# A change to a kernel

A Trainium2 kernel in Tile for eight cores. Each change is traced through the code before it is run; then its result is given, and at the end why.

## The inputs

From the reference program:

~~~python
D_MODEL = 1024
BATCH = 1
SEQ = 512
DEPTH = 2
CHUNK = 64
N_MIXERS = 2
FOX_HEADS = 16
FOX_HEAD_DIM = D_MODEL // FOX_HEADS
FOX_Q_BLOCK = 128
FOX_IN = 3 * D_MODEL + FOX_HEADS
GLA_HEADS = 4
GLA_KEY_DIM = D_MODEL // 2
GLA_VAL_DIM = D_MODEL
GLA_DK = GLA_KEY_DIM // GLA_HEADS
GLA_DV = GLA_VAL_DIM // GLA_HEADS
GLA_GATE_RANK = 16
GLA_GATE_TAU = 16.0
GLA_IN = 2 * GLA_KEY_DIM + GLA_VAL_DIM + GLA_GATE_RANK + GLA_VAL_DIM
D_FF = 4 * D_MODEL
EPS = 1e-6
N_FOX_LAYERS = (DEPTH + 1) // 2
N_GLA_LAYERS = DEPTH // 2
kernel_name = 'fox_gla_hybrid_trunk'
_drawn_inputs = setup_float32
def setup_float32(seed: int = 0) -> dict:
    key = jax.random.key(0)
    ks = jax.random.split(key, 14)
    D = D_MODEL
    nrm = jax.random.normal
    x = nrm(ks[0], (BATCH, SEQ, D), jnp.float32)
    fox_w_in = nrm(ks[1], (N_FOX_LAYERS, D, FOX_IN), jnp.float32) * D ** -0.5
    fox_b_f = jax.random.uniform(ks[2], (N_FOX_LAYERS, FOX_HEADS), jnp.float32, 0.0, 3.0)
    fox_w_out = nrm(ks[3], (N_FOX_LAYERS, D, D), jnp.float32) * D ** -0.5
    gla_w_in = nrm(ks[4], (N_GLA_LAYERS, D, GLA_IN), jnp.float32) * D ** -0.5
    gla_w_gate_up = nrm(ks[5], (N_GLA_LAYERS, GLA_GATE_RANK, GLA_KEY_DIM), jnp.float32) * GLA_GATE_RANK ** -0.5
    gla_b_gate = 0.1 * nrm(ks[6], (N_GLA_LAYERS, GLA_KEY_DIM), jnp.float32)
    gla_norm_g = 1.0 + 0.05 * nrm(ks[7], (N_GLA_LAYERS, GLA_DV), jnp.float32)
    gla_w_out = nrm(ks[8], (N_GLA_LAYERS, GLA_VAL_DIM, D), jnp.float32) * GLA_VAL_DIM ** -0.5
    mlp_w_up = nrm(ks[9], (DEPTH, D, D_FF), jnp.float32) * D ** -0.5
    mlp_w_down = nrm(ks[10], (DEPTH, D_FF, D), jnp.float32) * D_FF ** -0.5
    norm_mix_g = 1.0 + 0.05 * nrm(ks[11], (DEPTH, D), jnp.float32)
    norm_mlp_g = 1.0 + 0.05 * nrm(ks[12], (DEPTH, D), jnp.float32)
    norm_final_g = 1.0 + 0.05 * nrm(ks[13], (D,), jnp.float32)
    return {'x': x, 'fox_w_in': fox_w_in, 'fox_b_f': fox_b_f, 'fox_w_out': fox_w_out,
            'gla_w_in': gla_w_in, 'gla_w_gate_up': gla_w_gate_up, 'gla_b_gate': gla_b_gate,
            'gla_norm_g': gla_norm_g, 'gla_w_out': gla_w_out,
            'mlp_w_up': mlp_w_up, 'mlp_w_down': mlp_w_down,
            'norm_mix_g': norm_mix_g, 'norm_mlp_g': norm_mlp_g, 'norm_final_g': norm_final_g}
def setup_float32(seed=0):
    import zlib
    import numpy as np
    out = dict(_drawn_inputs(seed))
    spreads = {}
    factors = {'gla_b_gate': 2.983, 'gla_norm_g': 3.142}
    for name, (base, spread) in spreads.items():
        noise = np.random.default_rng([zlib.crc32(name.encode()), seed]).standard_normal(out[name].shape)
        drawn = base * np.exp(spread * noise) if base else spread * noise
        out[name] = __import__('jax').numpy.asarray(drawn.astype(out[name].dtype))
    for name, factor in factors.items():
        out[name] = (out[name] * factor).astype(out[name].dtype)
    return out
def setup_inputs():
    return {k: jnp.asarray(v).astype(jnp.bfloat16) for k, v in setup_float32(0).items()}
~~~

## The kernel

This version passes the check below. Lines that stand in the diff are not repeated here, as marked.

~~~python
import numpy as np
from concourse import mybir
import concourse.bass as bass
AF = mybir.ActivationFunctionType
OP = mybir.AluOpType
AX = mybir.AxisListType
BF = mybir.dt.bfloat16
F32 = mybir.dt.float32
U16 = mybir.dt.uint16
D = 1024
KT = 8
NCH = 4
T = 128
TC = 16
EPS = 1e-6
NEG = -1.0e30
ALL = ("core_a", "core_b", "hbm")
def input_shard_spec():
    return {
        "fox_b_f": (None, ALL),
        "fox_w_out": (None, ALL, None),
        "gla_w_gate_up": (None, None, ("core_a", "core_b")),
        "gla_b_gate": (None, ("core_a", "core_b")),
        "gla_norm_g": (None, "hbm"),
        "gla_w_out": (None, ALL, None),
        "mlp_w_up": (None, None, ALL),
        "mlp_w_down": (None, ALL, None),
    }
def _const_table():
    p = np.arange(128)[:, None]
    f = np.arange(128)[None, :]
    ident = (p == f).astype(np.float32)
    mqk = np.where(f <= p, 0.0, NEG).astype(np.float32)
    mkq = np.where(p <= f, 0.0, NEG).astype(np.float32)
    gmask = ((f >= p) & (f // 64 == p // 64)).astype(np.float32)
    pair = ((p % 16 == f % 16) & (p // 32 == f // 32)).astype(np.float32)
    rst = np.broadcast_to((f % 64 != 0).astype(np.float32), (128, 128))
    stack = (p % 16 == np.arange(16)[None, :]).astype(np.float32)
    nm = np.zeros((128, 2), np.float32)
    for b in (64, 96):
        nm[b + 1, 0] = -1.0
# ... lines 42 to 52 stand in the diff
    NA = 146
    sb = tc.sbuf_pool(name="sb", bufs=1)
    wk = tc.sbuf_pool(name="wk", bufs=2)
    pmm = tc.psum_pool(name="pmm", bufs=2)
    pout = tc.psum_pool(name="pout", bufs=2)
    pred = tc.psum_pool(name="pred", bufs=1)
    patt = tc.psum_pool(name="patt", bufs=3)
    with sb as sb, wk as wk, pmm as pmm, pout as pout, pred as pred, patt as patt:
# ... lines 61 to 237 stand in the diff
                return parts[b, c]
# ... lines 239 to 282 stand in the diff
                dve.scalar_tensor_tensor(t1[R, :], hi[R, :], nm1[R, :], cn[R, :], OP.mult, OP.add)
                mid = wk.tile([128, T], BF, name="fmid")
                dve.tensor_copy(mid[R, :], t1[R, :])
# ... lines 286 to 302 stand in the diff
                    for kt in range(c + 1):
                        ks = slice(kt * T, (kt + 1) * T)
# ... lines 305 to 313 stand in the diff
                den = wk.tile([128, T], F32, name="den")
# ... lines 315 to 384 stand in the diff
                dve.tensor_copy(kz[c][64:128, 1, :], pk[64:128, :])
# ... lines 386 to 436 stand in the diff
~~~

## The check

Each version is built for the chip and then run in the instruction-level simulator with its race detector on. The run must end, and the outputs must be finite and agree with the reference within bounds. A version can fail by a data race, a semaphore race, a deadlock, NaN or inf, wrong values, a read of memory that it has not written, or a refusal by the build. The simulator fills memory that was never written with NaN and refuses most reads of bytes that still belong to an earlier tile. Tile gives a tile its slot at its first write; tiles of one tag take their slots in the order in which the code first writes them, while other ready work may be reordered; a deadlock over slots is found when the kernel is built.

## Change 1, to the kernel above

~~~diff
--- before.py
+++ after.py
@@ -42,11 +42,39 @@
         nm[b + 2, 0] = -1.0
         nm[b + 2, 1] = -1.0
     return np.concatenate([ident, stack, nm, mqk, mkq, gmask, pair, rst], axis=1)
+class _Streams:
+    def __init__(self):
+        self.t = 0.0
+        self.flags = set()
+        self.live = []
+    def add(self, gen, prio, start=0.0):
+        self.live.append([start, prio, None, gen])
+    def run(self):
+        while self.live:
+            ok = [s for s in self.live if s[2] is None or s[2] in self.flags]
+            assert ok, "streams wait for each other"
+            ready = [s for s in ok if s[0] <= self.t]
+            if not ready:
+                self.t = min(s[0] for s in ok)
+                continue
+            s = min(ready, key=lambda q: q[1])
+            try:
+                cost, delay, prio, need = next(s[3])
+            except StopIteration:
+                self.live.remove(s)
+                continue
+            self.t += cost
+            s[0], s[1], s[2] = self.t + delay, prio, need
 def kernel(tc, ins, outs):
     nc = tc.nc
+    ET = mybir.EngineType
+    with tc.manual_schedule(engines={ET.PE, ET.Activation, ET.DVE, ET.Pool, ET.SP}):
+        _body(tc, nc, ins, outs)
+def _body(tc, nc, ins, outs):
     out = outs[0]
     x = ins["x"]
-    pe, dve, act, sp = nc.tensor, nc.vector, nc.scalar, nc.sync
+    pe, dve, act, sp, pool = nc.tensor, nc.vector, nc.scalar, nc.sync, nc.gpsimd
+    SYNC = mybir.DependencyInfo(mybir.DependencyClass.Sync, mybir.DependencyReason.DATA)
     tab = _const_table()
     NTAB = tab.shape[1]
     tab_d = nc.inline_tensor(np.ascontiguousarray(tab), name="ctab")
@@ -61,177 +89,205 @@
         pid = sp.partition_id()
         xs = sb.tile([64, D], BF, name="xs")
         for c in range(NCH):
-            sp.dma_start(out=xs[c * 16:(c + 1) * 16, :],
-                         in_=x[0, bass.ds(pid * TC + c * T, TC), :])
+            sp.dma_start(out=xs[c * TC:(c + 1) * TC, :], in_=x[0, bass.ds(pid * TC + c * T, TC), :])
+        act.preload_act_table_set("natural_log_exp_and_others")
         ctab = sb.tile([128, NTAB], F32, name="ctab_sb")
         act.dma_start(out=ctab[:, 0:NA], in_=tab_d[:, 0:NA])
-        gl = sb.tile([128, 128], BF, name="gl")
-        nc.gpsimd.memset(gl[:], 0.0)
+        gl = sb.tile([41, 128], BF, name="gl")
         act.dma_start(out=gl[0:16, :], in_=ins["norm_mix_g"].rearrange("l (k p) -> (l k) p", p=128))
         act.dma_start(out=gl[16:32, :], in_=ins["norm_mlp_g"].rearrange("l (k p) -> (l k) p", p=128))
         act.dma_start(out=gl[32:40, :], in_=ins["norm_final_g"].rearrange("(k p) -> k p", p=128))
         act.dma_start(out=gl[40:41, :], in_=ins["gla_norm_g"][:, :])
         bf2 = sb.tile([1, 2], BF, name="bf2")
         act.dma_start(out=bf2[:], in_=ins["fox_b_f"][:, :])
-        bfr = sb.tile([1, 128], BF, name="bfr")
-        nc.gpsimd.memset(bfr[:], 0.0)
-        for h, b in ((0, 64), (1, 96)):
-            nc.gpsimd.tensor_copy(bfr[:, b:b + 3], bf2[:, h:h + 1].to_broadcast([1, 3]))
         wi = ins["fox_w_in"]
+        wfr = sb.tile([128, KT, 2], BF, name="wfr")
+        sp.dma_start(out=wfr[:], in_=wi[0, :, bass.ds(pid * 2 + 3 * D, 2)].rearrange("(k p) c -> p k c", p=128))
         wfq = sb.tile([128, KT, 3, 128], BF, name="wfq")
         for j in range(3):
             sp.dma_start(out=wfq[:, :, j, :],
                          in_=wi[0, :, bass.ds(pid * 128 + j * D, 128)].rearrange("(k p) c -> p k c", p=128))
-        wfr = sb.tile([128, KT, 2], BF, name="wfr")
-        sp.dma_start(out=wfr[:], in_=wi[0, :, bass.ds(pid * 2 + 3 * D, 2)].rearrange("(k p) c -> p k c", p=128))
         act.dma_start(out=ctab[:, NA:], in_=tab_d[:, NA:])
+        paced = []
+        def load(dst, src):
+            d = sp.dma_start(out=dst, in_=src)
+            if len(paced) >= 2:
+                tc.add_manual_dep(d.ins, paced[-2].ins.name, SYNC, reason="pace the weight loads")
+            paced.append(d)
         wfo = sb.tile([128, D], BF, name="wfo")
-        sp.dma_start(out=wfo[:], in_=ins["fox_w_out"][0, :, :])
+        load(wfo[:], ins["fox_w_out"][0, :, :])
         wup, wdn = [], []
         for l in range(2):
             wup.append(sb.tile([128, KT, 512], BF, name=f"wup{l}"))
             wdn.append(sb.tile([128, 4, D], BF, name=f"wdn{l}"))
         def load_mlp(l):
-            sp.dma_start(out=wup[l][:], in_=ins["mlp_w_up"][l, :, :].rearrange("(k p) c -> p k c", p=128))
-            sp.dma_start(out=wdn[l][:], in_=ins["mlp_w_down"][l, :, :].rearrange("(k p) c -> p k c", p=128))
+            u = ins["mlp_w_up"][l, :, :].rearrange("(k p) c -> p k c", p=128)
+            d = ins["mlp_w_down"][l, :, :].rearrange("(k p) c -> p k c", p=128)
+            for q in range(2):
+                load(wup[l][:, q * 4:(q + 1) * 4, :], u[:, q * 4:(q + 1) * 4, :])
+            for q in range(2):
+                load(wdn[l][:, q * 2:(q + 1) * 2, :], d[:, q * 2:(q + 1) * 2, :])
         load_mlp(0)
         gi = ins["gla_w_in"]
-        head = pid // 2
+        headi = pid // 2
         wg = sb.tile([128, KT, 4, 128], BF, name="wg")
-        for j, off in enumerate([head * 128, head * 128 + 512, pid * 128 + 2064, pid * 128 + 1024]):
-            sp.dma_start(out=wg[:, :, j, :], in_=gi[0, :, bass.ds(off, 128)].rearrange("(k p) c -> p k c", p=128))
         wz = sb.tile([128, KT, 128], BF, name="wz")
-        nc.gpsimd.memset(wz[:], 0.0)
-        sp.dma_start(out=wz[:, :, 0:16], in_=gi[0, :, 2048:2064].rearrange("(k p) c -> p k c", p=128))
         gu = sb.tile([128, 128], BF, name="gu")
-        nc.gpsimd.memset(gu[:], 0.0)
-        sp.dma_start(out=gu[0:16, :], in_=ins["gla_w_gate_up"][0, :, :])
-        sp.dma_start(out=gu[32:33, :], in_=ins["gla_b_gate"][:, :])
         wgo = sb.tile([128, D], BF, name="wgo")
-        sp.dma_start(out=wgo[:], in_=ins["gla_w_out"][0, :, :])
-        load_mlp(1)
+        F = lambda a: a.bitcast(F32)
         ident = sb.tile([128, 128], BF, name="ident")
-        dve.tensor_copy(ident[:], ctab[:, 0:128])
         stack = sb.tile([128, 16], BF, name="stack")
-        dve.tensor_copy(stack[:], ctab[:, 128:144])
         nm1 = ctab[:, 144:145]
         nm2 = ctab[:, 145:146]
         mqk = sb.tile([128, 128], BF, name="mqk")
         mkq = sb.tile([128, 128], BF, name="mkq")
         gmask = sb.tile([128, 128], U16, name="gmask")
-        nc.gpsimd.tensor_copy(mqk[:], ctab[:, NA:NA + 128])
-        nc.gpsimd.tensor_copy(mkq[:], ctab[:, NA + 128:NA + 256])
-        nc.gpsimd.tensor_copy(gmask[:], ctab[:, NA + 256:NA + 384])
         pairm = sb.tile([128, 128], BF, name="pairm")
-        nc.gpsimd.tensor_copy(pairm[:], ctab[:, NA + 384:NA + 512])
         rst = ctab[:, NA + 512:NA + 640]
         onesb = sb.tile([128, 128], BF, name="onesb")
-        dve.memset(onesb[:], 1.0)
         onesf = sb.tile([128, 128], F32, name="onesf")
-        nc.gpsimd.memset(onesf[:], 1.0)
         epst = sb.tile([128, 1], F32, name="epst")
-        dve.memset(epst[:], EPS)
         wfp = sb.tile([128, KT, 128], BF, name="wfp")
-        nc.gpsimd.memset(wfp[:], 0.0)
-        for h, b in ((0, 64), (1, 96)):
-            nc.gpsimd.tensor_copy(wfp[:, :, b:b + 3], wfr[:, :, h:h + 1].to_broadcast([128, KT, 3]))
+        bfr = sb.tile([1, 128], BF, name="bfr")
         qa = [sb.tile([128, 512], BF, name=f"qa{h}") for h in range(2)]
         ka = [sb.tile([128, 512], BF, name=f"ka{h}") for h in range(2)]
-        for h, (cb, mb) in enumerate(((64, 96), (96, 64))):
-            nc.gpsimd.memset(qa[h][64:128, :], 0.0)
-            nc.gpsimd.memset(ka[h][64:128, :], 0.0)
-            nc.gpsimd.memset(qa[h][cb:cb + 3, :], 1.0)
-            nc.gpsimd.memset(ka[h][mb:mb + 1, :], 1.0)
         vx = [sb.tile([128, 3, 64], BF, name=f"vx{c}") for c in range(NCH)]
         mz = [sb.tile([128, 128], BF, name=f"mz{c}") for c in range(NCH)]
         at = [sb.tile([128, 128], BF, name=f"at{c}") for c in range(NCH)]
         kz = [sb.tile([128, 2, 128], BF, name=f"kz{c}") for c in range(NCH)]
         zt = [sb.tile([128, 128], BF, name=f"zt{c}") for c in range(NCH)]
-        for c in range(NCH):
-            nc.gpsimd.memset(vx[c][:, 1, :], 1.0)
-            nc.gpsimd.memset(mz[c][:], 0.0)
-            nc.gpsimd.memset(at[c][:], 0.0)
-            nc.gpsimd.memset(kz[c][:], 0.0)
-            nc.gpsimd.memset(zt[c][:], 0.0)
-            nc.gpsimd.memset(zt[c][32:33, :], 1.0)
+        gT = sb.tile([128, 42], F32, name="gT")
+        S = sb.tile([128, 128], F32, name="S")
+        pool.memset(onesb[:], 1.0)
+        pool.memset(epst[:], EPS)
+        pool.memset(bfr[:], 0.0)
+        pool.memset(F(wfp[:]), 0.0)
+        dve.memset(onesf[:], 1.0)
+        for h, (cb, mb) in enumerate(((64, 96), (96, 64))):
+            pool.memset(F(qa[h][64:128, :]), 0.0)
+            dve.memset(F(ka[h][64:128, :]), 0.0)
+        dve.tensor_copy(ident[:], ctab[:, 0:128])
+        dve.tensor_copy(stack[:], ctab[:, 128:144])
         hres = [sb.tile([128, KT, TC], F32, name=f"h{c}") for c in range(NCH)]
-        pgl = pred.tile([128, 128], BF, name="pgl", tag="red")
-        pe.transpose(pgl[:], gl[:], ident[:])
-        gT = sb.tile([128, 42], F32, name="gT")
-        dve.tensor_copy(gT[:, 0:41], pgl[:, 0:41])
-        pbf = pred.tile([128, 1], F32, name="pbf", tag="red")
-        pe.matmul(pbf[:], bfr[:], onesb[0:1, 0:1], start=True, stop=True)
-        dve.tensor_copy(gT[:, 41:42], pbf[:])
-        px = patt.tile([128, KT, 64], BF, name="px", tag="att")
-        for k in range(KT):
-            pe.transpose(px[:, k, :], xs[:, k * 128:(k + 1) * 128], ident[0:64, 0:64])
-        for c in range(NCH):
-            dve.tensor_copy(hres[c][:], px[:, :, c * TC:(c + 1) * TC])
         PW = 1026
         parts, recvs, mys, alls = {}, {}, {}, {}
         for b in range(4):
-            w = PW if b == 2 else D
-            for c in range(NCH):
-                recvs[b, c] = sb.tile([128, w], BF, name=f"recv{b}{c}")
+            for c in range(NCH):
+                recvs[b, c] = recvs[0, c] if b == 3 else sb.tile([128, PW if b == 2 else D], BF, name=f"recv{b}{c}")
         for b in range(5):
             for c in range(NCH):
                 mys[b, c] = sb.tile([128, KT, TC], BF, name=f"my{b}{c}")
                 alls[b, c] = sb.tile([128, 8, 128] if b == 4 else [128, 8, KT, TC], BF, name=f"all{b}{c}")
-        so = [t[:] for t in recvs.values()] + [t[:] for t in alls.values()]
+        so = [t[:] for (b, c), t in recvs.items() if b < 3] + [t[:] for t in alls.values()]
         GCOL = {0: 0, 1: 16, 2: 8, 3: 24, 4: 32}
         with tc.collective(replica_groups=[list(range(8))], shared_outs=so, sems=36) as cc:
             sems = list(cc.sems)
-            def norm_gather(b, c):
-                h = hres[c]
-                hg = wk.tile([128, KT, TC], F32, name="hg")
-                sq = wk.tile([128, KT, TC], BF, name="sq")
-                act.activation(sq[:], h[:], AF.Square)
-                g0 = GCOL[b]
-                dve.tensor_tensor(hg[:], h[:], gT[:, g0:g0 + 8].unsqueeze(2).to_broadcast([128, KT, TC]), OP.mult)
-                ps = pred.tile([128, TC], F32, name="pss", tag="red")
-                for k in range(KT):
-                    pe.matmul(ps[:], onesb[:], sq[:, k, :], start=(k == 0), stop=(k == KT - 1))
-                ln = wk.tile([128, TC], F32, name="ln")
-                act.activation(ln[:], ps[:], AF.Ln, bias=epst[:], scale=1.0 / D)
-                rs = wk.tile([128, TC], F32, name="rs")
-                act.activation(rs[:], ln[:], AF.Exp, scale=-0.5)
-                dve.tensor_tensor(mys[b, c][:], hg[:], rs[:].unsqueeze(1).to_broadcast([128, KT, TC]), OP.mult)
+            st = _Streams()
+            MM = 0.068
+            def gather(b, c, src, pat="R p k t -> S p R k t"):
                 s = sems.pop(0)
-                if b == 4:
-                    pf = pred.tile([128, 128], BF, name="pf", tag="red")
-                    pe.transpose(pf[:], mys[b, c][:].rearrange("p k t -> p (k t)"), ident[:])
-                    ft = wk.tile([128, 128], BF, name="ft")
-                    dve.tensor_copy(ft[:], pf[:])
-                    inc = cc.remote_dma_broadcast_einops(alls[b, c][:], ft[:], remote_sem=s,
-                                                         repeat="R q p -> S q R p")
-                else:
-                    inc = cc.remote_dma_broadcast_einops(alls[b, c][:], mys[b, c][:], remote_sem=s,
-                                                         repeat="R p k t -> S p R k t")
+                inc = cc.remote_dma_broadcast_einops(alls[b, c][:], src, remote_sem=s, repeat=pat)
                 cc.wait_inc(s, inc, acquire=[alls[b, c][:]])
-            def boundary(b, c):
+            pgl = pred.tile([128, 41], BF, name="pgl", tag="red")
+            pe.transpose(pgl[:], gl[:], ident[0:41, 0:41])
+            dve.tensor_copy(gT[:, 0:41], pgl[:])
+            px = patt.tile([128, KT, 64], BF, name="px", tag="att")
+            for k in range(KT):
+                pe.transpose(px[:, k, :], xs[:, k * 128:(k + 1) * 128], ident[0:64, 0:64])
+            sq0 = sb.tile([128, KT, 64], BF, name="sq0")
+            act.activation(sq0[:], px[:], AF.Square)
+            hg0 = sb.tile([128, KT, 64], F32, name="hg0")
+            dve.tensor_tensor(hg0[:], px[:], gT[:, 0:8].unsqueeze(2).to_broadcast([128, KT, 64]), OP.mult)
+            ps0 = pred.tile([128, 64], F32, name="ps0", tag="red")
+            for k in range(KT):
+                pe.matmul(ps0[:], onesb[:], sq0[:, k, :], start=(k == 0), stop=(k == KT - 1))
+            rs0 = sb.tile([128, 64], F32, name="rs0")
+            act.activation(rs0[:], ps0[:], AF.Ln, bias=epst[:], scale=1.0 / D)
+            act.activation(rs0[:], rs0[:], AF.Exp, scale=-0.5)
+            for c in range(NCH):
+                cs = slice(c * TC, (c + 1) * TC)
+                dve.tensor_tensor(mys[0, c][:], hg0[:, :, cs], rs0[:, cs].unsqueeze(1).to_broadcast([128, KT, TC]),
+                                  OP.mult)
+                gather(0, c, mys[0, c][:])
+            for h, (cb, mb) in enumerate(((64, 96), (96, 64))):
+                dve.memset(qa[h][cb:cb + 3, :], 1.0)
+                dve.memset(ka[h][mb:mb + 1, :], 1.0)
+                dve.tensor_copy(wfp[:, :, cb:cb + 3], wfr[:, :, h:h + 1].to_broadcast([128, KT, 3]))
+                dve.tensor_copy(bfr[:, cb:cb + 3], bf2[:, h:h + 1].to_broadcast([1, 3]))
+            pbf = pred.tile([128, 1], F32, name="pbf", tag="red")
+            pe.matmul(pbf[:], bfr[:], onesb[0:1, 0:1], start=True, stop=True)
+            dve.tensor_copy(gT[:, 41:42], pbf[:])
+            act.copy(mqk[:], ctab[:, NA:NA + 128])
+            act.copy(mkq[:], ctab[:, NA + 128:NA + 256])
+            for c in range(NCH):
+                pool.memset(vx[c][:, 1, :], 1.0)
+                pool.memset(F(mz[c][:]), 0.0)
+            for c in range(NCH):
+                act.copy(hres[c][:], px[:, :, c * TC:(c + 1) * TC])
+            pool.memset(F(wz[:]), 0.0)
+            pool.memset(F(gu[:]), 0.0)
+            for c in range(NCH):
+                pool.memset(F(at[c][:]), 0.0)
+                pool.memset(F(kz[c][:]), 0.0)
+                pool.memset(F(zt[c][:]), 0.0)
+                pool.memset(zt[c][32:33, :], 1.0)
+            pool.tensor_copy(gmask[:], ctab[:, NA + 256:NA + 384])
+            pool.tensor_copy(pairm[:], ctab[:, NA + 384:NA + 512])
+            for j, off in enumerate([headi * 128, headi * 128 + 512, pid * 128 + 2064, pid * 128 + 1024]):
+                load(wg[:, :, j, :], gi[0, :, bass.ds(off, 128)].rearrange("(k p) c -> p k c", p=128))
+            load(wz[:, :, 0:16], gi[0, :, 2048:2064].rearrange("(k p) c -> p k c", p=128))
+            load(gu[0:16, :], ins["gla_w_gate_up"][0, :, :])
+            load(gu[32:33, :], ins["gla_b_gate"][:, :])
+            load(wgo[:], ins["gla_w_out"][0, :, :])
+            load_mlp(1)
+            def boundary(b, c, nprio):
                 s = sems.pop(0)
-                inc = cc.remote_dma_broadcast_einops(recvs[b, c][:], parts[b, c][:, 0:(PW if b == 2 else D)], remote_sem=s,
-                                                     rearrange="R (S t) e -> S (R t) e")
+                inc = cc.remote_dma_broadcast_einops(recvs[b, c][:], parts[b, c][:, 0:(PW if b == 2 else D)],
+                                                     remote_sem=s, rearrange="R (S t) e -> S (R t) e")
                 cc.wait_inc(s, inc, acquire=[recvs[b, c][:]])
                 rv = recvs[b, c]
+                yield 0.0, 2.8, (-1, c), None
+                sk = stack[:]
                 if b == 2:
                     pq = pred.tile([128, 1], F32, name="pq", tag="red")
                     for j in range(2):
                         pe.matmul(pq[:], pairm[:], rv[:, D + j:D + j + 1], start=(j == 0), stop=(j == 1))
                     l1 = wk.tile([128, 1], F32, name="l1")
                     act.activation(l1[:], pq[:], AF.Ln, bias=epst[:], scale=1.0 / 256)
-                    r1 = wk.tile([128, 1], F32, name="r1")
-                    act.activation(r1[:], l1[:], AF.Exp, scale=-0.5)
-                    st = wk.tile([128, TC], BF, name="st")
-                    dve.tensor_scalar(st[:], stack[:], r1[:], None, OP.mult)
-                    st = st[:]
+                    act.activation(l1[:], l1[:], AF.Exp, scale=-0.5)
+                    sk = wk.tile([128, TC], BF, name="sk", bufs=4)
+                    dve.tensor_scalar(sk[:], stack[:], l1[:], None, OP.mult)
+                    sk = sk[:]
+                    yield 0.05, 1.2, (-1, c), None
+                pr = pred.tile([128, KT, TC], F32, name="pr", tag="red")
+                for k in range(KT):
+                    pe.matmul(pr[:, k, :], rv[:, k * 128:(k + 1) * 128], sk, start=True, stop=True)
+                h = hres[c]
+                dve.tensor_tensor(h[:], pr[:], h[:], OP.add)
+                sq = wk.tile([128, KT, TC], BF, name="sq", bufs=4)
+                dve.tensor_tensor(sq[:], h[:], h[:], OP.mult)
+                hg = wk.tile([128, KT, TC], F32, name="hg", bufs=4)
+                g0 = GCOL[b + 1]
+                dve.tensor_tensor(hg[:], h[:], gT[:, g0:g0 + 8].unsqueeze(2).to_broadcast([128, KT, TC]), OP.mult)
+                yield 0.3, 0.8, (-1, c), None
+                ps = pred.tile([128, TC], F32, name="pss", tag="red")
+                for k in range(KT):
+                    pe.matmul(ps[:], onesb[:], sq[:, k, :], start=(k == 0), stop=(k == KT - 1))
+                rs = wk.tile([128, TC], F32, name="rs")
+                act.activation(rs[:], ps[:], AF.Ln, bias=epst[:], scale=1.0 / D)
+                act.activation(rs[:], rs[:], AF.Exp, scale=-0.5)
+                my = mys[b + 1, c]
+                dve.tensor_tensor(my[:], hg[:], rs[:].unsqueeze(1).to_broadcast([128, KT, TC]), OP.mult)
+                if b == 3:
+                    yield 0.3, 1.2, (-1, c), None
+                    pf = pred.tile([128, 128], BF, name="pf", tag="red")
+                    pe.transpose(pf[:], my[:].rearrange("p k t -> p (k t)"), ident[:])
+                    ft = wk.tile([128, 128], BF, name="ft", bufs=4)
+                    dve.tensor_copy(ft[:], pf[:])
+                    gather(4, c, ft[:], "R q p -> S q R p")
                 else:
-                    st = stack[:]
-                pr = pred.tile([128, KT, TC], F32, name="pr", tag="red")
-                for k in range(KT):
-                    pe.matmul(pr[:, k, :], rv[:, k * 128:(k + 1) * 128], st, start=True, stop=True)
-                dve.tensor_tensor(hres[c][:], pr[:], hres[c][:], OP.add)
-                norm_gather(b + 1, c)
+                    gather(b + 1, c, my[:])
+                    yield 0.3, 3.2, nprio, None
             def new_part(b, c):
                 if (b, c) not in parts:
                     parts[b, c] = sb.tile([128, PW], BF, name="part", bufs=5)
@@ -239,44 +295,33 @@
             def out_proj(b, c, lhs, w):
                 pt = new_part(b, c)
                 n = len(lhs)
-                for hf in range(2):
-                    po = pout.tile([128, 512], F32, name="po", tag="po")
-                    for f in range(n):
-                        pe.matmul(po[:], lhs[f], w(f, hf), start=(f == 0), stop=(f == n - 1))
-                    if hf == 0:
-                        act.copy(pt[:, 0:512], po[:])
-                    else:
-                        dve.tensor_copy(pt[:, 512:1024], po[:])
-            cprev = [None]
+                po = [pout.tile([128, 512], F32, name="po", tag="po") for _ in range(2)]
+                for f0 in range(0, n, 2):
+                    for hf in range(2):
+                        for f in range(f0, min(n, f0 + 2)):
+                            pe.matmul(po[hf][:], lhs[f], w(f, hf), start=(f == 0), stop=(f == n - 1))
+                act.copy(pt[:, 0:512], po[0][:])
+                dve.tensor_copy(pt[:, 512:1024], po[1][:])
+            cprev = {}
             def fox(c):
+                P = (0, c)
                 hn = alls[0, c]
                 cs = slice(c * T, (c + 1) * T)
-                pqk = pmm.tile([128, 4, T], F32, name="pqk", tag="mm")
-                for j, w in enumerate([lambda k: wfp[:, k, :], lambda k: wfq[:, k, 0, :], lambda k: wfq[:, k, 1, :],
-                                       lambda k: wfq[:, k, 2, :]]):
-                    for k in range(KT):
-                        pe.matmul(pqk[:, j, :], w(k), hn[:, :, k, :], start=(k == 0), stop=(k == KT - 1))
                 R = slice(64, 99)
+                pf = pmm.tile([128, T], F32, name="pff", tag="mm")
+                for k in range(KT):
+                    pe.matmul(pf[:], wfp[:, k, :], hn[:, :, k, :], start=(k == 0), stop=(k == KT - 1))
                 a = wk.tile([128, T], F32, name="fa")
-                act.activation(a[R, :], pqk[R, 0, :], AF.Abs, bias=gT[R, 41:42])
+                act.activation(a[R, :], pf[R, :], AF.Abs, bias=gT[R, 41:42])
                 mn = wk.tile([128, T], F32, name="fmn")
-                dve.tensor_scalar(mn[R, :], pqk[R, 0, :], gT[R, 41:42], 0.0, OP.add, OP.min)
+                dve.tensor_scalar(mn[R, :], pf[R, :], gT[R, 41:42], 0.0, OP.add, OP.min)
                 act.activation(a[R, :], a[R, :], AF.Exp, scale=-1.0)
                 act.activation(a[R, :], a[R, :], AF.Ln, bias=1.0)
                 dve.tensor_tensor(a[R, :], a[R, :], mn[R, :], OP.subtract)
-                cn = wk.tile([128, T], F32, name="fcn")
+                cn = wk.tile([128, T], F32, name="fcn", bufs=4)
                 dve.tensor_tensor_scan(cn[R, :], onesf[R, :], a[R, :],
-                                       0.0 if c == 0 else cprev[0][R, T - 1:T], OP.mult, OP.add)
-                cprev[0] = cn
-                act.mul(qa[0][0:64, cs], pqk[0:64, 1, :], 0.125)
-                act.mul(qa[1][0:64, cs], pqk[64:128, 1, :], 0.125)
-                dve.tensor_copy(ka[0][0:64, cs], pqk[0:64, 2, :])
-                dve.tensor_copy(ka[1][0:64, cs], pqk[64:128, 2, :])
-                vT = wk.tile([128, T], BF, name="vT")
-                act.copy(vT[:], pqk[:, 3, :])
-                pv = patt.tile([128, T], BF, name="pv", tag="att")
-                pe.transpose(pv[:], vT[:], ident[:])
-                dve.tensor_copy(vx[c][:, 0:3:2, :], pv[:].rearrange("p (h d) -> p h d", h=2))
+                                       0.0 if c == 0 else cprev[c - 1][R, T - 1:T], OP.mult, OP.add)
+                cprev[c] = cn
                 hi = wk.tile([128, T], BF, name="fhi")
                 dve.tensor_copy(hi[R, :], cn[R, :])
                 t1 = wk.tile([128, T], F32, name="ft1")
@@ -286,17 +331,36 @@
                 for h, b in ((0, 64), (1, 96)):
                     r = slice(b, b + 3)
                     dve.scalar_tensor_tensor(ka[h][r, cs], mid[r, :], nm2[r, :], t1[r, :], OP.mult, OP.add)
+                tf = st.t + 8 * MM + 4.0
+                yield 8 * MM, 0.0, P, None
+                pqk = pmm.tile([128, 3, T], F32, name="pqk", tag="mm")
+                for j in (2, 0, 1):
+                    for k in range(KT):
+                        pe.matmul(pqk[:, j, :], wfq[:, k, j, :], hn[:, :, k, :], start=(k == 0), stop=(k == KT - 1))
+                vT = wk.tile([128, T], BF, name="vT", bufs=4)
+                act.copy(vT[:], pqk[:, 2, :])
+                act.mul(qa[0][0:64, cs], pqk[0:64, 0, :], 0.125)
+                dve.tensor_copy(ka[0][0:64, cs], pqk[0:64, 1, :])
+                act.mul(qa[1][0:64, cs], pqk[64:128, 0, :], 0.125)
+                dve.tensor_copy(ka[1][0:64, cs], pqk[64:128, 1, :])
+                yield 24 * MM, 0.5, P, None
+                pv = patt.tile([128, T], BF, name="pv", tag="att")
+                pe.transpose(pv[:], vT[:], ident[:])
+                dve.tensor_copy(vx[c][:, 0:3:2, :], pv[:].rearrange("p (h d) -> p h d", h=2))
+                st.flags.add(("kv", c))
+                yield MM, max(0.5, tf - st.t), P, (("kv", c - 1) if c else None)
                 n = (c + 1) * T
                 for h, mb in ((0, 96), (1, 64)):
                     s1 = patt.tile([128, 512], F32, name="s1", tag="att")
                     pe.matmul(s1[:, 0:n], qa[h][:, cs], ka[h][:, 0:n], start=True, stop=False, skip_group_check=True)
                     pe.matmul(s1[:, cs], ident[:], mqk[:], start=False, stop=True, skip_group_check=True)
                     dve.tensor_reduce(mz[c][:, mb:mb + 1], s1[:, 0:n], AX.X, OP.max, negate=True)
+                yield (2 * c + 4) * MM, 0.6 + 0.13 * c, P, None
                 pm = patt.tile([128, T], F32, name="pm", tag="att")
                 pe.matmul(pm[:], mz[c][:], ident[:], start=True, stop=True)
                 act.copy(qa[0][96:97, cs], pm[96:97, :])
                 dve.tensor_copy(qa[1][64:65, cs], pm[64:65, :])
-                po = pmm.tile([128, 2, T], F32, name="pav", tag="mm")
+                yield MM, 0.6, P, None
                 pts = []
                 for h in range(2):
                     s2 = patt.tile([128, 4, T], F32, name="s2", tag="att")
@@ -305,9 +369,11 @@
                         pe.matmul(s2[:, kt, :], ka[h][:, ks], qa[h][:, cs], start=True, stop=(kt < c),
                                   skip_group_check=True)
                     pe.matmul(s2[:, c, :], ident[:], mkq[:], start=False, stop=True, skip_group_check=True)
-                    pT = wk.tile([128, 4, T], BF, name=f"pT{h}")
+                    pT = wk.tile([128, 4, T], BF, name=f"pT{h}", bufs=3)
                     act.activation(pT[:, 0:c + 1, :], s2[:, 0:c + 1, :], AF.Exp)
                     pts.append(pT)
+                yield (2 * c + 4) * MM, 0.6 + 0.11 * c, P, None
+                po = pmm.tile([128, 2, T], F32, name="pav", tag="mm")
                 for h in range(2):
                     for kt in range(c + 1):
                         pe.matmul(po[:, h, :], vx[kt][:, h:h + 2, :], pts[h][:, kt, :], start=(kt == 0), stop=(kt == c))
@@ -315,70 +381,88 @@
                 act.activation(den[0:64, :], po[64:128, 0, :], AF.Ln)
                 act.activation(den[64:128, :], po[0:64, 1, :], AF.Ln)
                 act.activation(den[:], den[:], AF.Exp, scale=-1.0)
-                oT = wk.tile([128, T], BF, name="oT")
+                oT = wk.tile([128, T], BF, name="oT", bufs=4)
                 dve.tensor_tensor(oT[0:64, :], po[0:64, 0, :], den[0:64, :], OP.mult)
                 dve.tensor_tensor(oT[64:128, :], po[64:128, 1, :], den[64:128, :], OP.mult)
+                yield (2 * c + 2) * MM, 1.6, P, None
                 out_proj(0, c, [oT[:]], lambda f, hf: wfo[:, hf * 512:(hf + 1) * 512])
+                yield 8 * MM, 0.0, P, None
             def mlp(l, c):
+                P = (1 + 2 * l, c)
                 hn = alls[1 + 2 * l, c]
-                pu = pmm.tile([128, 4, T], F32, name="pu", tag="mm")
-                for f in range(4):
-                    for k in range(KT):
-                        pe.matmul(pu[:, f, :], wup[l][:, k, f * 128:(f + 1) * 128], hn[:, :, k, :],
-                                  start=(k == 0), stop=(k == KT - 1))
-                r = wk.tile([128, 4, T], BF, name="relu")
-                act.activation(r[:], pu[:], AF.Relu)
-                u2 = wk.tile([128, 4, T], BF, name="u2")
-                dve.tensor_tensor(u2[:], r[:], r[:], OP.mult)
-                out_proj(1 + 2 * l, c, [u2[:, f, :] for f in range(4)],
-                         lambda f, hf: wdn[l][:, f, hf * 512:(hf + 1) * 512])
-            S = sb.tile([128, 128], F32, name="S")
+                us = []
+                for q in range(2):
+                    pu = pmm.tile([128, 2, T], F32, name="pu", tag="mm")
+                    for f in range(2):
+                        for k in range(KT):
+                            ff = 2 * q + f
+                            pe.matmul(pu[:, f, :], wup[l][:, k, ff * 128:(ff + 1) * 128], hn[:, :, k, :],
+                                      start=(k == 0), stop=(k == KT - 1))
+                    r = wk.tile([128, 2, T], BF, name="relu")
+                    act.activation(r[:], pu[:], AF.Relu)
+                    u2 = wk.tile([128, 2, T], BF, name="u2", bufs=4)
+                    dve.tensor_tensor(u2[:], r[:], r[:], OP.mult)
+                    us += [u2[:, 0, :], u2[:, 1, :]]
+                    yield 16 * MM, 0.0, P, None
+                out_proj(1 + 2 * l, c, us, lambda f, hf: wdn[l][:, f, hf * 512:(hf + 1) * 512])
+                yield 32 * MM, 0.0, P, None
             def gla(c):
+                P = (2, c)
                 hn = alls[2, c]
-                pz = pmm.tile([128, 2, T], F32, name="pz", tag="mm")
-                for j, w in enumerate([lambda k: wz[:, k, :], lambda k: wg[:, k, 3, :]]):
-                    for k in range(KT):
-                        pe.matmul(pz[:, j, :], w(k), hn[:, :, k, :], start=(k == 0), stop=(k == KT - 1))
-                dve.tensor_copy(zt[c][0:16, :], pz[0:16, 0, :])
-                pg = pmm.tile([128, 4, T], F32, name="pg", tag="mm")
-                for j, jj in ((0, 0), (1, 1), (2, 3)):
-                    for k in range(KT):
-                        pe.matmul(pg[:, jj, :], wg[:, k, j, :], hn[:, :, k, :], start=(k == 0), stop=(k == KT - 1))
-                pe.matmul(pg[:, 2, :], gu[:], zt[c][:], start=True, stop=True)
-                vT = wk.tile([128, T], BF, name="vT")
-                act.copy(vT[:], pz[:, 1, :])
-                pv = patt.tile([128, T], BF, name="pgv", tag="att")
-                pe.transpose(pv[:], vT[:], ident[:])
-                v = wk.tile([128, 128], BF, name="gv")
-                dve.tensor_copy(v[:], pv[:])
+                pz = patt.tile([128, T], F32, name="pz", tag="att")
+                for k in range(KT):
+                    pe.matmul(pz[:], wz[:, k, :], hn[:, :, k, :], start=(k == 0), stop=(k == KT - 1))
+                dve.tensor_copy(zt[c][0:16, :], pz[0:16, :])
+                pg = pmm.tile([128, 2, T], F32, name="pgr", tag="mm")
+                for k in range(KT):
+                    pe.matmul(pg[:, 1, :], wg[:, k, 2, :], hn[:, :, k, :], start=(k == 0), stop=(k == KT - 1))
+                pe.matmul(pg[:, 0, :], gu[:], zt[c][:], start=True, stop=True)
                 ls = wk.tile([128, 2, T], F32, name="ls")
                 mn = wk.tile([128, 2, T], F32, name="gmn")
-                act.activation(ls[:], pg[:, 2:4, :], AF.Abs)
-                dve.tensor_scalar(mn[:], pg[:, 2:4, :], 0.0, None, OP.min)
+                rr = wk.tile([128, T], F32, name="rr")
+                act.activation(ls[:], pg[:], AF.Abs)
+                dve.tensor_scalar(mn[:], pg[:], 0.0, None, OP.min)
+                dve.tensor_copy(rr[:], pg[:, 1, :])
                 act.activation(ls[:], ls[:], AF.Exp, scale=-1.0)
                 act.activation(ls[:], ls[:], AF.Ln, bias=1.0)
                 dve.tensor_tensor(ls[:], mn[:], ls[:], OP.subtract)
                 bb = wk.tile([128, 2, 64], F32, name="bb")
                 dve.tensor_tensor_scan(bb[:].rearrange("p a b -> p (a b)"), rst, ls[:, 0, :], 0.0, OP.mult, OP.add)
-                sr = wk.tile([128, T], F32, name="sr")
-                act.activation(sr[:], ls[:, 1, :], AF.Exp)
-                dve.tensor_tensor(sr[:], pg[:, 3, :], sr[:], OP.mult)
                 bc = wk.tile([128, 2, 64], F32, name="bc")
                 dve.tensor_tensor(bc[:], bb[:], bb[:, :, 31:32].to_broadcast([128, 2, 64]), OP.subtract)
                 dve.tensor_scalar(bc[:], bc[:], 1280.0, -1280.0, OP.min, OP.max)
-                ee = wk.tile([128, 3, 2], F32, name="ee")
+                eq = wk.tile([128, T], F32, name="eq", bufs=4)
+                ek = wk.tile([128, T], F32, name="ek", bufs=4)
+                act.activation(ek[:], bc[:].rearrange("p a b -> p (a b)"), AF.Exp, scale=-1.0 / 16)
+                act.activation(eq[:], bc[:].rearrange("p a b -> p (a b)"), AF.Exp, scale=1.0 / 16)
+                ee = wk.tile([128, 3, 2], F32, name="ee", bufs=4)
                 dve.tensor_copy(ee[:, 0, :], bb[:, :, 31])
                 dve.tensor_copy(ee[:, 1, :], bb[:, :, 63])
                 dve.tensor_copy(ee[:, 2, :], bc[:, :, 63])
                 act.activation(ee[:], ee[:], AF.Exp, scale=1.0 / 16)
-                eq = wk.tile([128, T], F32, name="eq")
-                ek = wk.tile([128, T], F32, name="ek")
-                act.activation(eq[:], bc[:].rearrange("p a b -> p (a b)"), AF.Exp, scale=1.0 / 16)
-                act.activation(ek[:], bc[:].rearrange("p a b -> p (a b)"), AF.Exp, scale=-1.0 / 16)
-                qm = wk.tile([128, T], BF, name="qm")
-                km = wk.tile([128, T], BF, name="km")
-                dve.scalar_tensor_tensor(qm[:], pg[:, 0, :], float(128 ** -0.5), eq[:], OP.mult, OP.mult)
-                dve.tensor_tensor(km[:], pg[:, 1, :], ek[:], OP.mult)
+                sr = wk.tile([128, T], F32, name="sr", bufs=4)
+                act.activation(sr[:], ls[:, 1, :], AF.Exp)
+                dve.tensor_tensor(sr[:], rr[:], sr[:], OP.mult)
+                tg = st.t + 17 * MM + 3.6
+                yield 17 * MM, 0.0, P, None
+                pv0 = patt.tile([128, T], F32, name="pgv0", tag="att")
+                for k in range(KT):
+                    pe.matmul(pv0[:], wg[:, k, 3, :], hn[:, :, k, :], start=(k == 0), stop=(k == KT - 1))
+                vT = wk.tile([128, T], BF, name="vT", bufs=4)
+                act.copy(vT[:], pv0[:])
+                pqk = pmm.tile([128, 2, T], F32, name="pgqk", tag="mm")
+                for j in (1, 0):
+                    for k in range(KT):
+                        pe.matmul(pqk[:, j, :], wg[:, k, j, :], hn[:, :, k, :], start=(k == 0), stop=(k == KT - 1))
+                km = wk.tile([128, T], BF, name="km", bufs=4)
+                dve.tensor_tensor(km[:], pqk[:, 1, :], ek[:], OP.mult)
+                qm = wk.tile([128, T], BF, name="qm", bufs=4)
+                dve.scalar_tensor_tensor(qm[:], pqk[:, 0, :], float(128 ** -0.5), eq[:], OP.mult, OP.mult)
+                pv = patt.tile([128, T], BF, name="pgv", tag="att")
+                pe.transpose(pv[:], vT[:], ident[:])
+                v = wk.tile([128, 128], BF, name="gv", bufs=4)
+                dve.tensor_copy(v[:], pv[:])
+                yield 25 * MM, max(0.7, tg + 0.5 - st.t), P, None
                 pk = patt.tile([128, 128], BF, name="pk", tag="att")
                 pe.transpose(pk[:], km[:], ident[:])
                 act.copy(kz[c][0:64, 0, :], pk[0:64, :])
@@ -386,51 +470,54 @@
                 pa = patt.tile([128, 128], F32, name="pa", tag="att")
                 pe.matmul(pa[:], km[:], qm[:], start=True, stop=True)
                 dve.copy_predicated(at[c][:], gmask[:], pa[:])
+                yield 2 * MM, 0.6, P, (("S", c - 1) if c else None)
                 kv = patt.tile([128, 2, 128], F32, name="kv", tag="att")
                 for j in range(2):
                     pe.matmul(kv[:, j, :], kz[c][:, j, :], v[:], start=True, stop=True)
+                sms = []
+                for j in range(2):
+                    if c == 0 and j == 0:
+                        act.mul(S[:], kv[:, j, :], ee[:, 2, j:j + 1])
+                        continue
+                    sm = wk.tile([128, 128], BF, name="sm", bufs=4)
+                    dve.tensor_scalar(sm[:], S[:], ee[:, 0, j:j + 1], None, OP.mult)
+                    sms.append((j, sm))
+                    kvs = wk.tile([128, 128], F32, name="kvs")
+                    act.mul(kvs[:], kv[:, j, :], ee[:, 2, j:j + 1])
+                    dve.scalar_tensor_tensor(S[:], S[:], ee[:, 1, j:j + 1], kvs[:], OP.mult, OP.add)
+                st.flags.add(("S", c))
+                yield 2 * MM, 1.2, P, None
                 po = pmm.tile([128, T], F32, name="pgo", tag="mm")
                 pe.matmul(po[:], v[:], at[c][:], start=True, stop=False, skip_group_check=True)
-                for j in range(2):
-                    if not (c == 0 and j == 0):
-                        sm = wk.tile([128, 128], BF, name="sm")
-                        dve.tensor_scalar(sm[:], S[:], ee[:, 0, j:j + 1], None, OP.mult)
-                        pe.matmul(po[:, j * 64:(j + 1) * 64], sm[:], qm[:, j * 64:(j + 1) * 64], start=False,
-                                  stop=(j == 1), skip_group_check=True)
-                        kvs = wk.tile([128, 128], F32, name="kvs")
-                        act.mul(kvs[:], kv[:, j, :], ee[:, 2, j:j + 1])
-                        dve.scalar_tensor_tensor(S[:], S[:], ee[:, 1, j:j + 1], kvs[:], OP.mult, OP.add)
-                    else:
-                        act.mul(S[:], kv[:, j, :], ee[:, 2, j:j + 1])
-                o2 = wk.tile([128, T], BF, name="o2")
+                for j, sm in sms:
+                    pe.matmul(po[:, j * 64:(j + 1) * 64], sm[:], qm[:, j * 64:(j + 1) * 64], start=False,
+                              stop=(j == 1), skip_group_check=True)
+                o2 = wk.tile([128, T], BF, name="o2", bufs=4)
                 act.activation(o2[:], po[:], AF.Square)
-                y = wk.tile([128, T], BF, name="y")
+                y = wk.tile([128, T], BF, name="y", bufs=4)
                 dve.scalar_tensor_tensor(y[:], po[:], gT[:, 40:41], sr[:], OP.mult, OP.mult)
+                yield 3 * MM, 0.7, P, None
+                out_proj(2, c, [y[:]], lambda f, hf: wgo[:, hf * 512:(hf + 1) * 512])
                 pss = patt.tile([128, 1], F32, name="pgss", tag="att")
                 pe.matmul(pss[:], o2[:], onesb[:, 0:1], start=True, stop=True)
-                pt = new_part(2, c)
+                pt = parts[2, c]
                 dve.tensor_copy(pt[:, D:D + 1], pss[:])
                 dve.scalar_tensor_tensor(pt[:, D + 1:D + 2], pss[:], 1.0, pt[:, D:D + 1], OP.mult, OP.subtract)
-                out_proj(2, c, [y[:]], lambda f, hf: wgo[:, hf * 512:(hf + 1) * 512])
-            def final(c):
+                yield 8 * MM, 0.0, P, None
+            def chunk(c):
+                yield 0.0, 0.0, (0, c), None
+                yield from fox(c)
+                yield from boundary(0, c, (1, c))
+                yield from mlp(0, c)
+                yield from boundary(1, c, (2, c))
+                yield from gla(c)
+                yield from boundary(2, c, (3, c))
+                yield from mlp(1, c)
+                yield from boundary(3, c, (4, c))
+                o4 = out[0, c * T:(c + 1) * T, :].rearrange("(r t) (k p) -> k t r p", t=TC, p=128)
                 a = alls[4, c]
-                o4 = out[0, c * T:(c + 1) * T, :].rearrange("(r t) (k p) -> k t r p", t=TC, p=128)
-                for k in range(KT):
-                    eng = sp if k % 2 == 0 else act
-                    eng.dma_start(out=o4[k], in_=a[k * TC:(k + 1) * TC, :, :])
-            for c in range(NCH):
-                norm_gather(0, c)
-            for c in range(NCH):
-                fox(c)
-                boundary(0, c)
-            for c in range(NCH):
-                mlp(0, c)
-                boundary(1, c)
-            for c in range(NCH):
-                gla(c)
-                boundary(2, c)
-            for c in range(NCH):
-                mlp(1, c)
-                boundary(3, c)
-            for c in range(NCH):
-                final(c)
+                for k in range(KT):
+                    sp.dma_start(out=o4[k], in_=a[k * TC:(k + 1) * TC, :, :])
+            for c in range(NCH):
+                st.add(chunk(c), (0, c))
+            st.run()
~~~

### Trace

1. Hunks in order.
- `_Streams`: host-side ordering of generator segments. The body runs under `tc.manual_schedule` for five engines.
- Setup: `gl` becomes [41,128], memsets move between Pool and DVE (zeros through `F(...)`), SP loads are chained by `add_manual_dep`, and the first norm handles all chunks (`sq0`, `hg0`, `ps0`, `rs0`).
- Collectives: `recvs[3, c]` aliases `recvs[0, c]`; `gather` and `boundary` draw from 36 semaphores.
- `fox`, `mlp`, `gla`: split by `yield`, with smaller PSUM tiles and new `bufs`.
- End: four `chunk(c)` streams; output DMAs only on SP.

2. Does the scheduler ever reach its assert or a missing key? All four streams start at 0.0 with priority (0,c). Chunk 0 yields 0.0,0.0 and is picked again, so its first fox segment sets `cprev[0]` before chunk 1 begins. Chunk 1 reads `cprev[c - 1]` after that, and likewise to chunk 3. The need `("kv", c - 1)` is set two segments into chunk c-1 and `("S", c - 1)` in its state segment; neither setter needs a later chunk. Chunk 0 passes None. No circular need exists.

3. Does chunk 3 read K or V of chunk 0 or 1 before they are written? It needs only `("kv", 2)`. Chunk 0's third segment is ready 0.5 after its second; chunk 1 must spend 8 and 24 matmuls first, about 2.2. The lower chunk also wins ties, so flags appear as 0,1,2,3. `ka` and `vx` for all kt ≤ c are therefore written in program order.

4. Semaphores: `gather(0, c)` takes 4, `boundary` takes 16 (b = 0..3), and the gathers after it take 16. The sum is 36, matching `sems=36`; none is reused, so no wait can be met by another transfer's increments.

5. Fixed order makes slots the main danger: a tile kept across a `yield` must not need a slot freed by a later instruction. `fcn`, `vT`, `oT`, `hg`, `sq`, `sk`, `ft`, `eq`, `ek`, `ee`, `sr`, `km`, `qm`, `gv`, `o2`, `y` have 4 slots, at most one held by each of 4 chunks. `part` has 5, and each chunk's next segment sends it.

6. `pT0`/`pT1` have `bufs=3`. Could four chunks hold one? Chunk 0 becomes ready 0.6 after its s2 segment. Chunks 1 and 2 cost 6 and 8 matmuls, 0.41 and 0.54; after those 0.95 has passed and chunk 0 outranks chunk 3. For chunks 1, 2, 3 there are exactly three holders. The fourth never asks early.

7. `u2` has 4 slots, two per chunk in flight. Three chunks would have to be inside `mlp` together. One can be cut into only by a better priority: (3,0) by (1,3), say. A third would need (1,2) to arrive after (1,3), but chunk 2 precedes chunk 3 at every stage. Two chunks use four slots, which fits.

8. `sm` has 4 slots: chunk 0 holds 1, the others 2. Holding 5 would need the state segments of 0, 1 and 2 within about 1.2. With all chunks ready together, chunk 0 runs 1.16 then 1.70, and pauses until about 5.26. Chunk 1's first part starts at 2.86, so its pause ends near 8.1. Chunk 0's state segment falls near 7.0 and its `pgo` becomes ready at about 8.3, before chunk 1's state segment near 9. The gate pauses spread later chunks the same way. Two holders at most use four slots.

9. PSUM: `pmm` 2, `pout` 2, `pred` 1, `patt` 3 make eight banks. Every tile of tags `mm`, `red`, `att`, `po` is written and last read inside one segment; `pq`, `pr`, `pss`, `pf` each end before the next first write. `px` lives from setup until `act.copy(hres[c][:], px...)`, before any fox segment runs. In `out_proj` the two open groups are in two tiles, hence two banks. In `pgo`, the start covers all columns first and `sm` products add afterwards.

10. Does the alias of `recvs[3, c]` race with a peer's write? A peer sends b=3 after `mlp(1, c)`, which reads all of `alls[3, c]`, including this core's slice. That slice came from `hres[c]`, updated by `pr`, whose matmuls read `recvs[0, c]` in `boundary(0, c)`. Read, add, gather, semaphore, matmul and send form one chain, so the old bytes have been consumed. Of `recvs`, only the b < 3 tensors appear in `so`, so nothing is listed twice.

11. Could collective waits on one queue block across cores? All cores run the same order; each send in it depends only on earlier waits, and its own wait follows it. That order can be executed sequentially on every core. On SP, each paced load waits only for an earlier load.

12. First reads. `gl` drops its zero fill, but rows 0:16, 16:32, 32:40 and 40:41 are all loaded. `pgl` has 41 two-byte columns, odd: the Trainium skill's PSUM page says the unpaired last slot also zeroes the next half-word. That is column 41, inside the tile's own bank and not read, and the first 41 start word-aligned at unit step. `gT[:, 41:42]` comes from `pbf` before fox. `S` is first written by `act.mul` at c=0, j=0, and chunk 1 needs `("S", 0)`. `wz` columns beyond 16 and the `gu` gaps are zeroed before their loads.

13. Operand rules. Pool instructions touch only SBUF. `hg0` reads one PSUM operand, as do `km`, `qm` and `y`. `F` halves even bf16 widths, and the zero pattern is unchanged. The two engines reading `px` share a bank, where Tile orders the pair.

14. Space: the persistent tiles come to about 160,860 bytes per partition: `alls` 40,960, `recvs` 24,592, the MLP weights 32,768, `part` 10,260, and the rest. The `wk` pool adds about 43,370. The total is near 204,200, against about 208 KiB. Alignment padding of small tiles does not cover an 8 KiB gap.

15. Values. `sk` scales `stack` as before. `sq` by DVE equals Square. The gate bundle is now columns 0 (log gate) and 1 (r), filled by `gu` and `wg` j=2; `ls[:, 0]`, `ls[:, 1]` and `rr` match. V uses j=3, q j=0, k j=1. In fox, `pqk` 0,1,2 are q,k,v, matching the copies. `sm` reads S before its update, and the `pgo` product follows from the saved copy.

16. Weighing: no fault follows. The riskiest new accesses are the `recvs[0, c]` reuse, closed by the `alls[3, c]` dependency, and the slots held across yields, closed by the counts in steps 5 to 8. The remaining doubt is build checks on the odd transpose and the manual schedule. The forecast is that it passes.

Verdict before the run: it passes the check (chance of passing: 77 in 100).

### Result

The version passed the check.

## Why change 1 passed

A near version deadlocked:

~~~text
concourse.bass_interp.DeadlockException: Deadlock detected!
Tile ee_1447 (needed by I-1448, InstTensorCopy from kernel.py::439) is waiting for a slot of tag 'ee' (without tag= or offset=, a tile's tag is its name) of pool 'wk' (bufs=2); all of that tag's slots are held by ee_1239, ee_1350.
If the tiles on a line above must be live at the same time, raise bufs= for their tag or give some of them another tag.
Core 0, ins I-1449, InstTensorCopy from kernel.py::440 deadlocked waiting for instruction I-1448, InstTensorCopy from kernel.py::439 to start in instruction I-1449
[cut]
~~~

From that version to this one (the hunks that bear on the fault; 12 others are left out):

~~~diff
--- before.py
+++ after.py
@@ -432,14 +432,14 @@
                 dve.tensor_tensor(bc[:], bb[:], bb[:, :, 31:32].to_broadcast([128, 2, 64]), OP.subtract)
                 dve.tensor_scalar(bc[:], bc[:], 1280.0, -1280.0, OP.min, OP.max)
-                eq = wk.tile([128, T], F32, name="eq")
-                ek = wk.tile([128, T], F32, name="ek")
+                eq = wk.tile([128, T], F32, name="eq", bufs=4)
+                ek = wk.tile([128, T], F32, name="ek", bufs=4)
                 act.activation(ek[:], bc[:].rearrange("p a b -> p (a b)"), AF.Exp, scale=-1.0 / 16)
                 act.activation(eq[:], bc[:].rearrange("p a b -> p (a b)"), AF.Exp, scale=1.0 / 16)
-                ee = wk.tile([128, 3, 2], F32, name="ee")
+                ee = wk.tile([128, 3, 2], F32, name="ee", bufs=4)
                 dve.tensor_copy(ee[:, 0, :], bb[:, :, 31])
                 dve.tensor_copy(ee[:, 1, :], bb[:, :, 63])
                 dve.tensor_copy(ee[:, 2, :], bc[:, :, 63])
                 act.activation(ee[:], ee[:], AF.Exp, scale=1.0 / 16)
-                sr = wk.tile([128, T], F32, name="sr")
+                sr = wk.tile([128, T], F32, name="sr", bufs=4)
                 act.activation(sr[:], ls[:, 1, :], AF.Exp)
                 dve.tensor_tensor(sr[:], rr[:], sr[:], OP.mult)
~~~

The fragile place is a `wk` tile that outlives a `yield`. `manual_schedule` keeps the emitted order, so an instruction needing a slot freed only by later instructions on its own queue waits for ever.

`ee` is written in `gla`'s gate segment and last read three segments later, as `ee[:, 1, j:j + 1]` in the state segment. In between lie 24 projection matmuls and a transpose, a gate delay and the `pk` segment, during which `_Streams` lets other chunks run their gates. Replaying `run()` with all four chunks ready together puts chunk 2's gate at 5.71 and chunk 3's at 8.70, while chunk 0's state segment comes at 9.86. All four `ee` tiles are then live.

The near version had two slots. Its message says so: `ee_1447` waits, both held by `ee_1239` and `ee_1350`. By the hunk's numbering the blocked copy, line 439, is the one into `ee[:, 0, :]`, for a third chunk. `bufs=4` gives one slot per chunk, enough because each chunk enters `gla` once. `sr`, read even later for `y`, has the same cure; its own failure at two slots is not run.

The kernel before the change also had a two-slot `ee`, but `gla(c)` had no yields, so every read preceded the next chunk's write in code order. The rule comes from the message and the code.

On a chip. No chip run of this version is shown, and a pass in the simulator leaves that open.

The trace in hindsight. Step 5 decided it: four slots, "at most one held by each of 4 chunks".

Step 8 is false in its times. "pauses until about 5.26" leaves out the 1.70 cost that `run` adds before the delay; it is 6.96. Chunk 1's "near 8.1" is 9.81, and "state segment falls near 7.0" is 9.86 on the same assumption, which is itself a guess. The order it concluded survives.

Step 11: "waits only for an earlier load" is false; the `wz` and `gu` loads also wait for Pool memsets, which come earlier. Step 14: "160,860" adds up to 161,116, and the total to 204,484, still about 8,000 under the limit.

The result settles the odd transpose and the manual schedule for the checker only.

To carry over. When a kernel is cut into interleaved segments under a fixed order, count for each tag whose tiles cross a yield how many of its tiles all chunks together can hold before the first is released, and compare that with its `bufs`.
